# A change to a kernel

A Trainium2 kernel in raw Bass. Each change is traced through the code before it is run; then its result is given, and at the end why.

## The inputs

From the reference program:

~~~python
D_MODEL = 1024
BATCH = 1
SEQ = 256
DEPTH = 2
HEAD_DIM = 64
MIX_WIDTH = D_MODEL
FOX_HEADS = MIX_WIDTH // (4 * HEAD_DIM)
MOBA_HEADS = MIX_WIDTH // (4 * HEAD_DIM)
RWKV_HEADS = MIX_WIDTH // (2 * HEAD_DIM)
FOX_WIDTH = FOX_HEADS * HEAD_DIM
MOBA_WIDTH = MOBA_HEADS * HEAD_DIM
RWKV_WIDTH = RWKV_HEADS * HEAD_DIM
RWKV_DECAY_LORA = 64
RWKV_ICLR_LORA = 64
RWKV_GATE_LORA = 160
RWKV_GN_EPS = 64e-5
FOX_IN = 3 * FOX_WIDTH + FOX_HEADS
MOBA_IN = 3 * MOBA_WIDTH
RWKV_IN = 3 * RWKV_WIDTH + RWKV_DECAY_LORA + RWKV_ICLR_LORA + RWKV_GATE_LORA
IN_WIDTH = FOX_IN + MOBA_IN + RWKV_IN
FOX_QBLOCK = 128
MOBA_BLOCK = 256
MOBA_TOPK = 3
MOBA_QCHUNK = 32
ROPE_THETA = 500000.0
ROPE_DIM = HEAD_DIM // 4
FFN_DIM = 2816
MEM_LEN = 256
XATTN_HEADS = 4
XATTN_HEAD_DIM = 128
XATTN_WIDTH = XATTN_HEADS * XATTN_HEAD_DIM
NORM_EPS = 1e-6
CONV_WIDTH = 512
CONV_KSIZE = 3
ATTN_HEADS = 8
ATTN_WIDTH = ATTN_HEADS * HEAD_DIM
IDX_HEADS = 8
IDX_DIM = 64
INDEX_TOPK = 256
Q_BLOCK = 128
def setup_inputs(seed=0):
    out = dict(first_inputs(seed))
    for name, value in second_inputs(seed + 1).items():
        if name != "x":
            out[name + "_2"] = value
    return out
def setup_inputs(seed=0):
    import zlib
    import numpy as np
    out = dict(_drawn_inputs(seed))
    spreads = {}
    factors = {'ffn1_norm': 2.978,
     'fox_q_gain': 8.0,
     'fox_k_gain': 8.0,
     'moba_q_gain': 8.0,
     'moba_k_gain': 8.0,
     'rwkv_k_k': 4.614,
     'rwkv_ln_w': 4.202,
     'rwkv_ln_b': 3.519,
     'xattn_norm': 8.0,
     'xattn_mem_norm': 8.0,
     'xattn_q_gain': 8.0,
     'xattn_k_gain': 8.0,
     'ffn2_norm': 3.615,
     'q_norm_g_2': 29.268,
     'k_norm_g_2': 32.713,
     'norm_g_2': 2.811,
     'pool_scale_2': 8.0}
    for name, (base, spread) in spreads.items():
        noise = np.random.default_rng([zlib.crc32(name.encode()), seed]).standard_normal(out[name].shape)
        drawn = base * np.exp(spread * noise) if base else spread * noise
        out[name] = __import__('jax').numpy.asarray(drawn.astype(out[name].dtype))
    for name, factor in factors.items():
        out[name] = (out[name] * factor).astype(out[name].dtype)
    return out
~~~

## The kernel

This version passes the check below. Parts that the changes do not touch are left out, as marked.

~~~python
import numpy as np
import concourse.bass as bass
from concourse import mybir
F32 = mybir.dt.float32
F32R = mybir.dt.float32r
BF16 = mybir.dt.bfloat16
I32 = mybir.dt.int32
ACT = mybir.ActivationFunctionType
ALU = mybir.AluOpType
AX = mybir.AxisListType.X
P = 128
S = 256
NT = S // P
D = 1024
DEPTH = 2
# ... lines 16 to 19 left out
HD = 64
# ... lines 21 to 44 left out
    same = (s // 64) == (t // 64)
# ... lines 46 to 83 left out
    def mark(self, ins, *what):
        self.n += 1
        if self.known:
            assert self.values[what] == self.n, what
        else:
            assert what not in self.values, what
            self.values[what] = self.n
        ins.then_inc(self.sem, 1)
# ... lines 92 to 95 left out
SIGNALS = ("split_hi", "split_lo", "unit_used",
           "turned", "turned_hi", "turned_lo", "squares", "mean_square", "rstd",
           "tile_done", "silu", "h_ready", "h_turned", "ht_hi", "ht_lo", "x_done", "z_act", "z_dve", "z_act1",
           "rw_pe", "rw_act", "rw_dve", "rw_pool", "at_pe", "at_act", "at_dve", "at_pool",
           "kv_pe", "kv_act", "kv_dve", "kv_pool", "xa_pe", "xa_act", "xa_dve", "xa_pool",
           "sp_pe", "sp_act", "sp_dve", "sp_pool", "cv_pe", "cv_act", "cv_dve", "merge", "cleared")
class Program:
    def __init__(self, nc, a, values, known):
# ... lines 104 to 112 left out
        self.rw_pe, self.rw_act, self.rw_dve, self.rw_pool = s["rw_pe"], s["rw_act"], s["rw_dve"], s["rw_pool"]
        self.at_pe, self.at_act, self.at_dve, self.at_pool = s["at_pe"], s["at_act"], s["at_dve"], s["at_pool"]
# ... lines 115 to 139 left out
        self.PS = nc.alloc_psum_tensor("ps", [P, 8 * 512], F32)
        self.places1()
        self.places2()
    def bank(self, b, n=512, nb=1):
        return self.PS[:, b * 512:b * 512 + (n if nb == 1 else nb * 512)]
    def c(self, name):
        o, n = COFF[name]
        return self.C[:, o:o + n]
# ... lines 148 to 156 left out
    def places1(self):
# ... lines 158 to 163 left out
        self.AR, self.BK = self.mem(2, 4, S), self.mem(2, 4, S)
# ... lines 165 to 168 left out
        self.LM = self.BK.rearrange("p a h k -> p (a h k)")[:, 0:3 * S].rearrange("p (i k) -> p i k", i=3)
        self.ZR = self.E2
        self.MK = self.mem(NT, 8, 4, HD)
        t2 = self.mem(2048)
        self.T2 = [[t2[:, 512 * (2 * t + g):512 * (2 * t + g + 1)].rearrange("p (a h c) -> p a h c", a=2, h=4)
# ... lines 174 to 187 left out
        self.LF, self.LN = (sm[:, o:o + 8].rearrange("p (t h) -> p t h", t=NT) for o in (176, 184))
        self.part = sm[:, 192:196]
        self.nrm, self.wc = sm[:, 208:224], sm[:, 224:240].rearrange("p (h c) -> p h c", h=4)
        self.bonus, self.var, self.MU = ([sm[:, o + 8 * t:o + 8 * t + 8] for t in range(NT)] for o in (240, 256, 272))
        self.bonus2 = sm[:, 240:256]
        two = lambda x: x.rearrange("p (h k) -> p h k", h=2)
        turned = hsg.rearrange("p a t b -> p (a t b)")
        self.mQK = turned.rearrange("p (h k) -> p h k", h=4)
        self.aQT = {True: self.mem(2, S), False: self.mQK[:, 0:2, :]}
        self.aKT = {True: self.mem(2, S), False: self.mQK[:, 2:4, :]}
        mk = self.MK.rearrange("p t h a c -> p (t h a c)")
        four = lambda x: x.rearrange("p (h k) -> p h k", h=4)
        self.aSB = {(True, 0): four(mk[:, 0:512]), (True, 1): four(mk[:, 512:1536]), (False, 0): four(mk[:, 1536:2048]),
                    (False, 1): self.E2}
# ... lines 202 to 207 stand in the diff
        self.kKT = both[:, 0:1024].rearrange("p (h k) -> p h k", h=4)
        self.kV = both[:, 1024:2048].rearrange("p (t d) -> p t d", t=NT)
        self.kK, self.ktmp = hsg.rearrange("p a t b -> p a (t b)"), xn[:, 0:1024]
        end, self.top = self.top, self.wide
        self.xQT, self.xSQ = self.mem(4, S), self.mem(4, S)
        self.xP = [self.mem(2, S) for i in range(4)]
        self.xPT = [self.mem(4 * P) for i in range(4)]
        self.xrq, self.xmx, self.xsm, self.xev = sm[:, 0:8], sm[:, 8:16], sm[:, 32:40], sm[:, 40:42]
        assert self.top <= end - 3072
    def places2(self):
# ... lines 218 to 259 left out
    def act_split(self, n=1):
        act = self.nc.scalar
        for _ in range(n):
# ... lines 263 to 268 left out
            self.split_hi.mark(act.activation(self.weights(self.whi, u), self.weights(self.raw, u), ACT.Copy), u)
# ... lines 270 to 278 left out
    def pe_unit(self, jobs, ahi, alo, late=(), late_at=1, midway=None, between=None):
# ... lines 280 to 283 left out
        for n, (out, kk, kt, t, start) in enumerate(jobs):
# ... lines 285 to 292 left out
            pe.matmul(out, a_h, hi, start=start, stop=False, skip_group_check=True)
            pe.matmul(out, a_h, lo, start=False, stop=False, skip_group_check=True)
            last = pe.matmul(out, a_l, hi, start=False, stop=True, skip_group_check=True)
# ... lines 296 to 299 left out
    def pe_unit_turned(self, n, blocks):
# ... lines 301 to 304 left out
        for kk in range(2):
            kt = 2 * n + kk
            for out, c, w, first in blocks:
                hi, lo = self.whi[i][:, kk, c:c + w], self.wlo[i][:, kk, c:c + w]
                pe.matmul(out, hi, self.AHI[:, kt, :], start=first and kt == 0, stop=False, skip_group_check=True)
                pe.matmul(out, hi, self.ALO[:, kt, :], start=False, stop=False, skip_group_check=True)
                last = pe.matmul(out, lo, self.AHI[:, kt, :], start=False, stop=True, skip_group_check=True)
        self.unit_used.mark(last, u)
    def pe_gemm(self, banks, nk, kt0=0, width=512, key=None, first=True, late=(), units=None):
        pe = self.nc.tensor
        for u in range(nk // 2) if units is None else units:
# ... lines 316 to 321 left out
    def pe_turn(self, key, cols, banks, ready, kt0=0):
        pe = self.nc.tensor
        for k, src in enumerate(cols):
            pe.wait_ge(*ready[k * len(ready) // len(cols)])
# ... lines 326 to 389 left out
    def tiles(self, src, n=8, skip=0):
# ... lines 391 to 572 left out
    def act_cols(self, blk, l, g, unit, dst, col, bank, width=512, func=ACT.Copy):
# ... lines 574 to 577 left out
    def act_cols1(self, blk, l, g, unit, dst, col, bank, width=512, func=ACT.Copy):
# ... lines 579 to 582 left out
    def dve_cols(self, blk, l, g, unit, dst, col, bank, width=512):
# ... lines 584 to 616 left out
        m.mark(dve.tensor_tensor(x1, x1, cb, ALU.mult), key, "products")
# ... lines 618 to 641 left out
    def pe_probs(self, key, nh, nkt, SB, banks, m, ma, md):
        pe = self.nc.tensor
        todo = [(h, k) for h in range(nh) for k in range(nkt)]
        for g in range(len(todo) // 4):
            pe.wait_ge(*ma(key, "exp", todo[4 * g + 3][0]))
# ... lines 647 to 664 left out
    def dve_recip(self, key, nh, sm, ma, m):
        dve = self.nc.vector
        dve.wait_ge(*ma(key, "exp", nh - 1))
# ... lines 668 to 685 left out
    def act_mix_squares(self, l):
        act = self.nc.scalar
        for h in range(2):
            cols = slice(h * 512, (h + 1) * 512)
# ... lines 690 to 707 left out
    def act_mix_spread(self, l):
        act = self.nc.scalar
        act.wait_ge(*self.rw_pe("rms", l))
# ... lines 711 to 722 left out
    def pv(self, at, i, w=P):
# ... lines 724 to 775 left out
    def pe_rw_lora(self, l):
# ... lines 777 to 784 left out
        for i in range(4):
            ins = pe.matmul(self.half((6, 7), i), W[0:64, 2, i * P:(i + 1) * P], self.LM[0:64, 2, :], start=True, stop=True,
                            skip_group_check=True)
# ... lines 788 to 792 left out
    def act_rw_lora(self, l):
        act, m = self.nc.scalar, self.rw_act
        for t in range(NT):
            act.wait_ge(*self.rw_pe("w", l, t))
            m.mark(act.activation(self.SGW[:, t, :], self.bank(4 + t), ACT.Sigmoid), "w", l, t)
        act.wait_ge(*self.rw_pe("a", l))
        for i in range(4):
            m.mark(act.activation(self.AT[:, i, :], self.half((6, 7), i), ACT.Sigmoid, bias=self.pv(PV_A0, i)), "a", l, i)
        act.wait_ge(*self.rw_pe("forget", l))
        m.mark(act.activation(self.Z[:, :, ZF:ZF + 4], self.bank(1)[:, S:S + 8].rearrange("p (t h) -> p t h", t=NT),
                              ACT.Copy), "forget", l)
    def pe_rw_cum(self, l, t):
        pe = self.nc.tensor
        pe.wait_ge(*(self.rw_act("a", l, 3) if t else self.rw_act("w", l, 1)))
        for i in range(4):
            ins = pe.matmul(self.half((4 + 2 * t, 5 + 2 * t), i), self.SGW[:, t, i * P:(i + 1) * P], self.c("cums"),
                            start=True, stop=True, skip_group_check=True)
        self.rw_pe.mark(ins, "cum", l, t)
    def act_rw_decay(self, l, t):
        act, m = self.nc.scalar, self.rw_act
        src = self.bank(4 + 2 * t, nb=2).rearrange("p (h x) -> p h x", h=4)
        ts = slice(t * P, (t + 1) * P)
        act.wait_ge(*self.rw_pe("cum", l, t))
        m.mark(act.activation(self.E1[:, :, ts], src[:, :, 0:P], ACT.Exp), "exp cum", l, t)
        m.mark(act.activation(self.E2[:, :, ts], src[:, :, 0:P], ACT.Exp, scale=-1.0), "exp -cum", l, t)
        m.mark(act.activation(self.E3[:, :, ts], src[:, :, P:2 * P], ACT.Exp), "exp before", l, t)
        if t:
            act.wait_ge(*self.rw_act("exp cum", l, 1))
            m.mark(act.activation(self.wc, self.E1.rearrange("p h (c x) -> p h c x", c=4)[:, :, :, HD - 1], ACT.Copy),
# ... lines 822 to 832 left out
    def pe_rw_length(self, l):
        pe = self.nc.tensor
        pe.wait_ge(*self.rw_act("exp before", l, 1))
        pe.wait_ge(*self.rw_act("square", l, 3))
        for t in range(NT):
            for i in range(4):
                o = 8 * t + 2 * i
                ins = pe.matmul(self.bank(6)[:, o:o + 2], self.SQ[:, i, t * P:(t + 1) * P], self.c("ones64"), start=True,
                                stop=True, skip_group_check=True)
        self.rw_pe.mark(ins, "square sum", l)
    def dve_rw_length(self, l):
        dve = self.nc.vector
        dve.wait_ge(*self.rw_pe("square sum", l))
# ... lines 846 to 850 left out
    def pe_rw_spread(self, l):
        pe = self.nc.tensor
        pe.wait_ge(*self.rw_pool("length", l))
        pe.wait_ge(*self.at_dve(("fox", l, 0), "out"))
        for t in range(NT):
            for h in range(8):
                po = HD * (h % 2)
                ins = pe.matmul(self.half((6, 7), h // 2)[po:po + HD, t * P:(t + 1) * P],
                                self.nrm[:, 8 * t + h:8 * t + h + 1].to_broadcast([P, HD]), self.c("ident"), start=True,
                                stop=True, skip_group_check=True)
        self.rw_pe.mark(ins, "spread", l)
    def dve_rw_rates(self, l):
        dve, m = self.nc.vector, self.rw_dve
        dve.wait_ge(*self.rw_act("rate", l, 3))
        dve.wait_ge(*self.rw_act("exp -cum", l, 1))
        m.mark(dve.tensor_tensor(self.BK[:, 1], self.KA, self.E2, ALU.mult), "rate e", l)
        m.mark(dve.tensor_tensor(self.AT, self.AT, self.E2, ALU.mult), "a e", l)
    def dve_rw_keys_k(self, l):
# ... lines 869 to 871 left out
        m.mark(dve.tensor_tensor(self.BK[:, 1], self.BK[:, 1], self.KT, ALU.mult), "k w", l)
    def dve_rw_keys(self, l):
        dve, m = self.nc.vector, self.rw_dve
        A, B, K = self.AR[:, 0], self.BK[:, 0], self.KT
        dve.wait_ge(*self.rw_pe("spread", l))
# ... lines 877 to 882 left out
        dve.wait_ge(*self.rw_act("exp before", l, 1))
# ... lines 884 to 890 left out
    def dve_rw_queries(self, l):
        dve, m = self.nc.vector, self.rw_dve
        dve.wait_ge(*self.rw_act("exp cum", l, 1))
        dve.wait_ge(*m("mixed", "r", l, 3))
        m.mark(dve.tensor_tensor(self.AR[:, 1], self.RT, self.E1, ALU.mult), "r w", l)
    def act_rw_bonus(self, l):
        act = self.nc.scalar
        act.wait_ge(*self.rw_dve("r w", l))
        for i in range(4):
            self.rw_act.mark(act.activation(self.RT[:, i, :], self.RT[:, i, :], ACT.Copy, scale=self.pv(PV_RK, i)),
# ... lines 901 to 906 left out
    def dve_rw_end(self, l, part):
        dve, m = self.nc.vector, self.rw_dve
        wc = self.wc.unsqueeze(3).to_broadcast([P, 4, 4, HD])
        c4 = lambda x: x.rearrange("p h (c x) -> p h c x", c=4)
        dve.wait_ge(*self.rw_act("whole", l))
        if part == 0:
            dve.wait_ge(*m("a w", l))
            m.mark(dve.tensor_tensor(c4(self.E3), c4(self.BK[:, 0]), wc, ALU.mult), "b end", l)
        else:
            dve.wait_ge(*m("k w", l))
            m.mark(dve.tensor_tensor(c4(self.E2), c4(self.BK[:, 1]), wc, ALU.mult), "k end", l)
    def pe_rw_by_token(self, l, name, src, banks, need):
# ... lines 919 to 921 left out
        for t in range(NT):
            for i in range(4):
                ins = pe.transpose(self.bank(banks[t])[:, i * P:(i + 1) * P], src[:, i, t * P:(t + 1) * P], self.c("ident"))
            self.rw_pe.mark(ins, "by token", name, l, t)
    def act_rw_by_token(self, l, name, dst, banks):
        act = self.nc.scalar
        for t in range(NT):
            act.wait_ge(*self.rw_pe("by token", name, l, t))
            self.rw_act.mark(act.activation(dst[:, t, :], self.bank(banks[t]), ACT.Copy), "by token", name, l, t)
    def pe_rw_products(self, l, t, part):
        pe, m = self.nc.tensor, self.rw_pe
        if t == 0 and part[0] == 0:
            for what in ("a w", "k w", "r w"):
# ... lines 935 to 960 stand in the diff
    GROUPS4 = ((0, 0), (0, 1), (1, 0), (1, 1))
    def x4(self, t, g):
        return self.bank(4 + 2 * t + g, 4 * HD).rearrange("p (h c) -> p h c", h=4)
    def t4(self, t, g):
        return self.bank(4 + 2 * t + g)[:, 4 * HD:8 * HD].rearrange("p (h c) -> p h c", h=4)
    def b4(self, n):
        return self.c(n).unsqueeze(1).to_broadcast([P, 4, HD])
    def pe_rw_inv0(self, l):
        pe = self.nc.tensor
        for t, g in self.GROUPS4:
            pe.wait_ge(*self.rw_dve("masked", l, 1, 2 * t + g))
            for i in range(4):
                for c in range(2):
                    cols = slice(t * P + c * HD, t * P + (c + 1) * HD)
                    ins = pe.matmul(self.x4(t, g)[c * HD:(c + 1) * HD, i, :], self.AR[HD * g:HD * (g + 1), 0, i, cols],
                                    self.BK[HD * g:HD * (g + 1), 0, i, cols], start=True, stop=True, skip_group_check=True)
            self.rw_pe.mark(ins, "inv0", l, t, g)
    def dve_rw_inv0(self, l, groups):
        dve, m = self.nc.vector, self.rw_dve
        for t, g in groups:
            T = self.T2[t][g]
            dve.wait_ge(*m("masked", l, t, 2 + g))
            m.mark(dve.tensor_tensor(T[:, 0], self.MK[:, t, g::2, 0, :], self.b4("lowT0"), ALU.mult), "TIT 0", l, t, g)
            dve.wait_ge(*self.rw_pe("inv0", l, t, g))
            m.mark(dve.tensor_tensor(T[:, 1], self.x4(t, g), self.b4("low0"), ALU.mult), "TI 0", l, t, g)
            eye = self.c("ident64").unsqueeze(1).to_broadcast([P, 8, HD])
# ... lines 987 to 989 left out
    def pe_rw_level(self, l, lv):
        pe, m = self.nc.tensor, self.rw_pe
        for t, g in self.GROUPS4:
            pe.wait_ge(*self.rw_dve("T", l, t, g, lv - 1))
            for i in range(4):
                for c in range(2):
                    co = slice(c * HD, (c + 1) * HD)
                    ins = pe.matmul(self.x4(t, g)[co, i, :], self.MK[co, t, 2 * i + g, 0, :], self.T2[t][g][co, 1, i, :],
                                    start=True, stop=True, skip_group_check=True)
            m.mark(ins, "level x", l, t, g, lv)
        for t, g in self.GROUPS4:
            T, X = self.T2[t][g], self.XG[t][g]
            pe.wait_ge(*self.rw_dve("X", l, t, g, lv))
            for i in range(4):
                for c in range(2):
                    co = slice(c * HD, (c + 1) * HD)
                    ins = pe.matmul(self.x4(t, g)[co, i, :], X[co, i, :], T[co, 0, i, :], start=True, stop=True,
                                    skip_group_check=True)
                    if lv < 5:
                        ins = pe.matmul(self.t4(t, g)[co, i, :], T[co, 0, i, :], X[co, i, :], start=True, stop=True,
                                        skip_group_check=True)
            m.mark(ins, "level", l, t, g, lv)
    def dve_rw_level(self, l, lv):
        dve, m = self.nc.vector, self.rw_dve
        for t, g in self.GROUPS4:
            dve.wait_ge(*self.rw_pe("level x", l, t, g, lv))
            m.mark(dve.tensor_tensor(self.XG[t][g], self.x4(t, g), self.b4(f"low{lv}"), ALU.mult), "X", l, t, g, lv)
        for t, g in self.GROUPS4:
            n = 2 if lv < 5 else 1
            T = self.T2[t][g][:, 0:n].rearrange("p a h c -> p (a h c)")
            dve.wait_ge(*self.rw_pe("level", l, t, g, lv))
# ... lines 1021 to 1023 left out
    def pool_rw_clear(self, l):
        pool = self.nc.gpsimd
        pool.wait_ge(*self.rw_pe("by token", "b", l, 1))
        self.rw_pool.mark(pool.memset(self.ST, 0.0), "clear", l)
    def pe_rw_rhs(self, l, t, c):
        pe, m = self.nc.tensor, self.rw_pe
        co, cols = slice(c * HD, (c + 1) * HD), slice(t * P + c * HD, t * P + (c + 1) * HD)
        first = t == 0 and c == 0
        if c == 0:
# ... lines 1033 to 1038 left out
            for h in range(8):
                hc = slice(h * HD, (h + 1) * HD)
                for both in (slice(0, HD), slice(HD, P)):
                    ins = pe.matmul(self.bank(4)[both, hc], self.MK[both, t, h, 2, :], self.VAL[both, t, hc],
                                    start=h == 0, stop=False, skip_group_check=True)
        if not first:
            pe.wait_ge(*self.rw_before(l, t, c))
            for i in range(4):
                ins = pe.matmul(self.bank(4)[co, i * P:(i + 1) * P], self.AR[:, 0, i, cols], self.ST[:, i, :],
                                start=False, stop=True, skip_group_check=True)
        m.mark(ins, "rhs", l, t, c)
    def pe_rw_early(self, l, t, c):
        pe = self.nc.tensor
        co, cols = slice(c * HD, (c + 1) * HD), slice(t * P + c * HD, t * P + (c + 1) * HD)
        if t == 0 and c == 0:
            pe.wait_ge(*self.rw_act("by token", "k", l, 1))
        for h in range(8 if t == 0 or c == 0 else 0):
            hc, po, i = slice(h * HD, (h + 1) * HD), HD * (h % 2), h // 2
            pe.matmul(self.bank(6)[po:po + HD, i * HD:(i + 1) * HD], self.KWE[co, t, hc], self.VAL[co, t, hc],
                      start=h < 2, stop=False, skip_group_check=True)
        for h in range(8 if c == 0 else 0):
            hc = slice(h * HD, (h + 1) * HD)
            for both in (slice(0, HD), slice(HD, P)):
                pe.matmul(self.bank(7)[both, hc], self.MK[both, t, h, 3, :], self.VAL[both, t, hc], start=h == 0,
                          stop=False, skip_group_check=True)
        if t or c:
            for i in range(4):
                pe.matmul(self.bank(7)[co, i * P:(i + 1) * P], self.AR[:, 1, i, cols], self.ST[:, i, :], start=False,
                          stop=False, skip_group_check=True)
    def pe_rw_u(self, l, t, c):
        pe, co = self.nc.tensor, slice(c * HD, (c + 1) * HD)
        pe.wait_ge(*self.rw_act("rhs", l, t, c))
        for h in range(8):
            hc = slice(h * HD, (h + 1) * HD)
            ins = pe.matmul(self.bank(5)[co, hc], self.T2[t][h % 2][co, 0, h // 2, :], self.RHS[co, hc], start=True,
                            stop=True, skip_group_check=True)
        self.rw_pe.mark(ins, "u", l, t, c)
    def pe_rw_state(self, l, t, c):
        pe, co = self.nc.tensor, slice(c * HD, (c + 1) * HD)
        pe.wait_ge(*self.rw_act("u", l, t, c))
        if t == 0 or c == 0:
            for h in range(8):
                hc, po, i = slice(h * HD, (h + 1) * HD), HD * (h % 2), h // 2
                ins = pe.matmul(self.bank(6)[po:po + HD, i * HD:(i + 1) * HD], self.BWE[co, t, hc], self.U[co, hc],
                                start=False, stop=True, skip_group_check=True)
            self.rw_pe.mark(ins, "state", l, t, c)
        for h in range(8):
            hc = slice(h * HD, (h + 1) * HD)
            ins = pe.matmul(self.bank(7)[co, hc], self.MK[co, t, h, 1, :], self.U[co, hc], start=False, stop=True,
                            skip_group_check=True)
        self.rw_pe.mark(ins, "y", l, t, c)
    def act_rw_chunk_rhs(self, l, t, c):
        act, co = self.nc.scalar, slice(c * HD, (c + 1) * HD)
        act.wait_ge(*self.rw_pe("rhs", l, t, c))
        self.rw_act.mark(act.activation(self.RHS[co, :], self.bank(4)[co, :], ACT.Copy), "rhs", l, t, c)
    def act_rw_chunk_u(self, l, t, c):
        act, co = self.nc.scalar, slice(c * HD, (c + 1) * HD)
        act.wait_ge(*self.rw_pe("u", l, t, c))
# ... lines 1097 to 1103 left out
    def dve_rw_chunk(self, l, t, c):
# ... lines 1105 to 1108 left out
        dve.wait_ge(*self.rw_pe("state", l, t, c))
        ps = self.bank(6, 256).rearrange("p (h d) -> p h d", h=4)
        for g in range(2):
            po = slice(HD * g, HD * (g + 1))
# ... lines 1113 to 1127 left out
    def act_rw_bonus_out(self, l, b):
        act = self.nc.scalar
        act.wait_ge(*self.rw_pe("bonus", l))
# ... lines 1131 to 1136 left out
    def act_rw_gate(self, l, t, b):
        act = self.nc.scalar
        act.wait_ge(*self.rw_pe("gate", l, t))
        self.rw_act.mark(act.activation(self.G[:, t, :], self.bank(b), ACT.Copy), "gate", l, t)
    def pool_rw_out(self, l, t):
# ... lines 1142 to 1147 left out
        pool.wait_ge(*self.rw_pe("gate", l, 1))
# ... lines 1149 to 1156 left out
    def dve_rw_centre(self, l, t):
        dve, m, MU = self.nc.vector, self.rw_dve, self.MU[t]
        h3 = lambda x: x.rearrange("p (h d) -> p h d", h=8)
        dve.wait_ge(*self.rw_pe("y", l, t, 1))
# ... lines 1161 to 1197 left out
    def act_at_squares(self, l, q):
# ... lines 1199 to 1201 left out
        if not q:
            act.wait_ge(*self.at_dve("sum", l, True))
        self.at_act.mark(act.activation(self.asq.rearrange("p (t c) -> p t c", t=NT), self.at_columns(q), ACT.Square),
                         "squares", l, q)
    def dve_at_norm(self, l, q):
        dve, m, sm = self.nc.vector, self.at_dve, self.at_lengths(q)
        dve.wait_ge(*self.at_act("squares", l, q))
# ... lines 1209 to 1211 left out
    def pool_at_norm(self, l, q):
        self.pool_power(("length", l, q), self.at_lengths(q), self.at_pool, self.at_dve("mean", l, q))
    def dve_at_scale(self, l, q):
        dve, m, x = self.nc.vector, self.at_dve, self.at_columns(q)
# ... lines 1216 to 1219 left out
        m.mark(dve.tensor_tensor(x4, x4, sm.unsqueeze(3).to_broadcast([P, NT, 8, HD]), ALU.mult), "scaled", l, q)
        dve.wait_ge(*m.last())
        dve.wait_ge(self.d_rows, 16 * (l + 1))
        m.mark(dve.tensor_tensor(x, x, self.rows[:, gain:gain + 512].unsqueeze(1).to_broadcast([P, NT, 512]), ALU.mult),
               "gained", l, q)
    def dve_at_rope(self, l, q):
        dve, m = self.nc.vector, self.at_dve
# ... lines 1227 to 1229 left out
        cb, sb = (self.CS[:, :, i, :].unsqueeze(2).to_broadcast([P, NT, 4, 8]) for i in range(2))
        v = self.atmp.rearrange("p (a t h d) -> p a t h d", a=3, t=NT, h=4)
        dve.wait_ge(*self.at_act("sin"))
# ... lines 1233 to 1236 left out
        m.mark(dve.tensor_tensor(x1, x1, cb, ALU.mult), "products", l, q)
# ... lines 1238 to 1244 left out
    def dve_angles(self):
        dve, m, pos = self.nc.vector, self.at_dve, self.SM[:, 296:298]
# ... lines 1247 to 1262 left out
        for i, part in enumerate(TWO_PI):
            dve.wait_ge(*m.last())
            m.mark(dve.scalar_tensor_tensor(ang, n, -part, ang, ALU.mult, ALU.add), "less", i)
# ... lines 1266 to 1269 left out
    def act_angles(self):
        act = self.nc.scalar
        ang, n = self.angles()
        act.wait_ge(*self.at_dve("angles"))
        self.at_act.mark(act.activation(self.CS, ang, ACT.Sin), "sin")
    def dve_at_tables(self, l, part):
        dve, m = self.nc.vector, self.at_dve
        f, ab = self.forget()
        if part == 0:
            fb = self.rows[:, R_FB:R_FB + 4].unsqueeze(1).to_broadcast([P, NT, 4])
# ... lines 1280 to 1284 left out
        else:
            dve.wait_ge(*self.at_act("log", l))
# ... lines 1287 to 1290 left out
            m.mark(dve.tensor_scalar(self.LN, self.LF, -1.0, None, ALU.mult), "log f", l)
    def act_at_tables(self, l):
        act, m = self.nc.scalar, self.at_act
        f, ab = self.forget()
        act.wait_ge(*self.at_dve("f abs", l))
        m.mark(act.activation(ab, ab, ACT.Exp, scale=-1.0), "exp", l)
        act.wait_ge(*m.last())
        m.mark(act.activation(ab, ab, ACT.Ln, bias=1.0), "log", l)
    def vbank(self, fox, qt):
        return 7 if fox else 2 if qt else 3
    def pe_mo_turn(self, l, t):
        pe = self.nc.tensor
        if t == 0:
            pe.wait_ge(*self.at_dve("roped", l, False))
            pe.wait_ge(*self.rw_dve("kk", l, 3))
        else:
            pe.wait_ge(*self.at_act(("turn", l, False, 0)))
        for i, src in enumerate((ZQ + 256, ZQ + 384, ZK + 256, ZK + 384)):
            ins = pe.transpose(self.bank(6)[:, i * P:(i + 1) * P], self.Z[:, t, src:src + P], self.c("ident"))
        self.at_pe.mark(ins, ("turn", l, False, t))
    def act_mo_turn(self, l, t):
        self.act_turn_plain(("turn", l, False, t), self.mQK[:, :, t * P:(t + 1) * P], 4, 6,
                            self.at_pe(("turn", l, False, t)), self.at_act)
    def pe_at_turn(self, l, t):
        pe = self.nc.tensor
        if t == 0:
            pe.wait_ge(*self.at_dve("gained", l, False))
            for sem, value in self.z_done(l, 3):
                pe.wait_ge(sem, value)
        for i, src in enumerate((ZQ, ZK)):
            if t:
                pe.wait_ge(*self.at_act(("turn", l, True, i)))
            self.pe_turn_plain(("turn", l, True, 2 * t + i), self.Z[:, t, src:src + 256], 2, 2 + i, self.at_pe)
    def act_at_turn(self, l, t):
        for i, dst in enumerate((self.aQT[True], self.aKT[True])):
            self.act_turn_plain(("turn", l, True, 2 * t + i), dst[:, :, t * P:(t + 1) * P], 2, 2 + i,
# ... lines 1327 to 1338 stand in the diff
                pe.wait_ge(*self.at_dve(self.akey(l, False, 0), "out"))
# ... lines 1340 to 1355 stand in the diff
        nk, scale = P * (qt + 1), float(HD) ** -0.5
        mask = self.c("causal").unsqueeze(1).to_broadcast([P, 2, P])
        dve.wait_ge(*m.last())
        dve.wait_ge(*self.at_pe(key, "scores"))
        if qt and not fox:
            dve.wait_ge(*self.rw_dve("mixed", "v", l, 3))
        for g in range(2):
            ps, dst = self.bank(2 + g).rearrange("p (s k) -> p s k", s=2), SB[:, g::2, :]
            m.mark(dve.scalar_tensor_tensor(dst[:, :, nk - P:nk], ps[:, :, nk - P:nk], scale, mask, ALU.mult, ALU.add),
                   key, "masked", g)
# ... lines 1366 to 1368 left out
    def act_at_exp(self, l, fox, qt):
        key = self.akey(l, fox, qt)
        self.act_exp(key, 4, self.aSB[fox, qt], self.SM[:, 32:36], self.SM[:, 48:52], self.at_act,
                     self.at_dve(key, "shift"))
    def pe_at_probs(self, l, fox, qt):
        self.pe_probs(self.akey(l, fox, qt), 4, qt + 1, self.aSB[fox, qt], (2, 3), self.at_pe, self.at_act, self.at_dve)
    def act_at_probs(self, l, fox, qt):
        self.act_probs(self.akey(l, fox, qt), 4 * (qt + 1), self.aPT[fox, qt], (2, 3), self.at_pe, self.at_act)
    def dve_at_probs(self, l, fox, qt):
        key = self.akey(l, fox, qt)
        self.dve_recip(key, 4, self.SM[:, 48:52], self.at_act, self.at_dve)
        self.dve_probs(key, 4 * (qt + 1), self.aPT[fox, qt], (2, 3), self.at_pe, self.at_dve)
    def pe_at_values(self, l, fox, qt):
        off = ZV + self.aq(fox)
        before = {(True, 0): self.rw_act("exp before", l, 1), (True, 1): self.rw_dve("kk", l, 3),
                  (False, 0): self.at_dve(("moba", l, 0), "masked", 1)}
        if (fox, qt) in before:
            self.nc.tensor.wait_ge(*before[fox, qt])
        self.pe_values(self.akey(l, fox, qt), 4, HD, qt + 1, self.aPT[fox, qt],
                       lambda h, k: self.Z[:, k, off + h * HD:off + (h + 1) * HD], self.vbank(fox, qt), self.at_pe, self.at_act,
                       self.at_dve)
    def dve_at_values(self, l, fox, qt):
        off = ZQ + self.aq(fox)
        self.dve_values(self.akey(l, fox, qt), 4, HD, self.Z[:, qt, off:off + 256], self.SM[:, 48:52], self.vbank(fox, qt),
                        self.at_pe, self.at_dve)
    def pe_kv_turn(self, l, k0, n):
        pe = self.nc.tensor
        if k0 == 0:
            pe.wait_ge(self.d_mem, 16 * (l + 1))
            pe.wait_ge(*self.at_dve(("moba", l, 1), "out"))
# ... lines 1399 to 1407 left out
    def act_kv_squares(self, l):
        self.nc.scalar.wait_ge(*self.rw_pe("square sum", l))
# ... lines 1410 to 1413 left out
    def pe_kv(self, l, part, u):
        pe, n, b = self.nc.tensor, u, 0 if part else 2
        if u == 0:
            pe.wait_ge(*self.turned_lo(("mem", l), 7))
            if part:
# ... lines 1419 to 1421 left out
    def act_kv(self, l, part):
        act, m, b = self.nc.scalar, self.kv_act, 0 if part else 2
        if part == 0:
            act.wait_ge(*self.rstd(("mem", l)))
        act.wait_ge(*self.unit_used(self.unit(l, "kv") + 4 * part + 3))
        for t in range(NT):
            m.mark(act.activation((self.kV if part else self.kK)[:, t, :], self.bank(b + t), ACT.Copy, scale=self.rs(1, t)),
                   "v" if part else "k", l, t)
    def dve_kv_norm(self, l, part):
        dve, x, sm, m = self.nc.vector, self.kK.rearrange("p t c -> p (t c)"), self.SM[:, 400:408], self.kv_dve
        if part == 0:
# ... lines 1433 to 1448 left out
    def pe_xa_scores(self, l, i):
        pe, (hp, t) = self.nc.tensor, self.PAIRS[i]
        pe.wait_ge(*(self.xa_act("q", l) if hp else self.xa_dve("q", l)))
# ... lines 1452 to 1454 left out
        for n in range(2):
            h = 2 * hp + n
            ins = pe.matmul(self.bank(4 + i)[:, n * S:(n + 1) * S], self.xQT[:, h, t * P:(t + 1) * P], self.kKT[:, h, :],
                            start=True, stop=True, skip_group_check=True)
        self.xa_pe.mark(ins, "scores", l, i)
    def pe_xa_length(self, l, hp):
        pe = self.nc.tensor
        pe.wait_ge(*self.xa_act("square", l, hp))
        for t in range(NT):
            for n in range(2):
                o = 4 * hp + 2 * t + n
                ins = pe.matmul(self.bank(2 + hp)[:, o:o + 1], self.xSQ[:, 2 * hp + n, t * P:(t + 1) * P],
                                self.c("cum")[:, P:P + 1], start=True, stop=True, skip_group_check=True)
        self.xa_pe.mark(ins, "length", l, hp)
# ... lines 1469 to 1480 left out
    def pe_xa_values(self, l, i):
        pe, (hp, t) = self.nc.tensor, self.PAIRS[i]
# ... lines 1483 to 1485 left out
        pe.wait_ge(*(self.xa_act("moved", l, i) if hp else self.xa_dve("moved", l, i)))
        for n in range(2):
            h = 2 * hp + n
            for k in range(NT):
                ins = pe.matmul(self.bank(hp)[:, n * S + t * P:n * S + (t + 1) * P], self.kV[:, k, h * P:(h + 1) * P],
                                self.xPT[i][:, (2 * n + k) * P:(2 * n + k + 1) * P], start=k == 0, stop=k == NT - 1,
                                skip_group_check=True)
        self.xa_pe.mark(ins, "values", l, i)
    def pe_xo(self, l, h, half, between=None):
        pe = self.nc.tensor
        pe.wait_ge(*self.turned_lo(("xo", l), half))
        if half == 0:
            pe.wait_ge(*self.xa_act("exp", l, 2 * h + 1, 1))
# ... lines 1499 to 1526 left out
        act, (hp, t) = self.nc.scalar, self.PAIRS[i]
# ... lines 1528 to 1537 left out
    def act_xo(self, l, hp):
        act = self.nc.scalar
        act.wait_ge(*self.xa_pe("values", l, 2 * hp + 1))
# ... lines 1541 to 1551 left out
        two = lambda x, hp: x[:, 2 * hp:2 * hp + 2, :]
# ... lines 1553 to 1555 left out
        for hp in range(2):
# ... lines 1557 to 1569 left out
    def dve_xa_length(self, l, hp):
        dve, o = self.nc.vector, 4 * hp
        four = lambda x: x[:, o:o + 4].rearrange("p (t n) -> p t n", t=NT)
        dve.wait_ge(*self.xa_pe("length", l, hp))
# ... lines 1574 to 1583 left out
    def dve_xa_probs(self, l, i):
        dve, m, sm = self.nc.vector, self.xa_dve, self.xsm[:, 2 * i:2 * i + 2]
        dve.wait_ge(*self.xa_act("exp", l, i, 1))
        m.mark(dve.reciprocal(sm, sm), "whole", l, i)
        dve.wait_ge(*m.last())
        m.mark(dve.tensor_tensor(self.xP[i], self.xP[i], sm.unsqueeze(2).to_broadcast([P, 2, S]), ALU.mult), "probs", l, i)
# ... lines 1590 to 1593 left out
    def dve_xo(self, l, hp):
        dve = self.nc.vector
        dve.wait_ge(*self.turned_hi(("xo", l), hp))
        self.turned_lo.mark(dve.tensor_tensor(self.ALO[:, 2 * hp:2 * hp + 2, :],
                                              self.bank(hp).rearrange("p (k s) -> p k s", k=2),
                                              self.AHI[:, 2 * hp:2 * hp + 2, :].bitcast(F32), ALU.subtract), ("xo", l), hp)
# ... lines 1600 to 1632 left out
    def pool_xa(self, l):
        pool = self.nc.gpsimd
        for hp in range(2):
            x = self.xrq[:, 4 * hp:4 * hp + 4]
            pool.wait_ge(*self.xa_dve("length", l, hp))
            self.xa_pool.mark(pool.tensor_tensor(x, x, self.minus_half[:, 0:4], ALU.pow), "power", l, hp)
# ... lines 1639 to 1641 left out
    def unit2(self, l, stage):
        first = {"p": 0, "outs": 69, "w_o": 81}
# ... lines 1644 to 1657 left out
    def act_z(self, l, g):
        act = self.nc.scalar
        act.wait_ge(*self.unit_used(self.z_unit(l, g)))
        self.z_act.mark(act.activation(self.Z[:, 0, 512 * (g - 1):512 * g], self.bank(self.ZB[g][0]), ACT.Copy,
# ... lines 1662 to 1687 left out
    def pe_mix(self, l):
# ... lines 1689 to 1699 left out
        next(queries)
        self.pe_rw_cum(l, 0)
        self.pe_rw_cum(l, 1)
        for n in range(4):
            next(keys)
        for n in range(4):
            next(values)
        for sem, value in self.z_done(l, 2):
            pe.wait_ge(sem, value)
        self.pe_rw_cols(l, 0, (0, 1))
# ... lines 1710 to 1715 stand in the diff
        pe.wait_ge(*self.rw_act("exp before", l, 0))
        self.pe_rw_cols(l, 0, (4, 5))
        self.pe_rw_cols(l, 1, (4, 5))
        self.pe_at_probs(l, True, 0)
        self.pe_rw_length(l)
        self.pe_at_values(l, True, 0)
        self.pe_at_scores(l, True, 1)
        self.pe_rw_spread(l)
        self.pe_rw_cols(l, 2, (4, 5))
        self.pe_rw_cols(l, 3, (4, 5))
# ... lines 1726 to 1798 left out
    def act_mix(self, l):
# ... lines 1800 to 1819 left out
        self.act_at_tables(l)
        if l == 0:
            self.act_angles()
        self.act_split(1)
        self.act_rw_rates(l)
        self.act_split(1)
        self.act_z(l, 2)
        self.act_at_squares(l, False)
        self.act_split(4)
        self.act_z(l, 3)
        self.act_split(2)
# ... lines 1831 to 1836 stand in the diff
        self.act_at_exp(l, True, 0)
        self.act_split(2)
        self.act_at_probs(l, True, 0)
        self.act_at_exp(l, True, 1)
        self.act_split(1)
        self.act_mo_turn(l, 0)
        self.act_at_probs(l, True, 1)
        self.act_rw_mix(l, "r", self.RT, PV_OMR)
        self.act_split(2)
        self.act_mo_turn(l, 1)
        self.act_split(1)
# ... lines 1848 to 2092 left out
    def dve_turn_pairs(self, key, x, nh, part=0):
# ... lines 2094 to 2102 left out
            m.mark(dve.tensor_tensor(x1, x1, c, ALU.mult), key, "products")
# ... lines 2104 to 2179 left out
    def sp_rows(self, qt, h):
        nk, first = P * (qt + 1), HD * (h % 2)
        bank, slot = (4 + h % 2, h // 2) if qt == 0 else (4 + 2 * (h // 4) + h % 2, (h // 2) % 2)
        return self.bank(bank)[:, slot * nk:(slot + 1) * nk], first
    def pe_sp_scores(self, l, qt, index):
        pe = self.nc.tensor
        nk, qs = P * (qt + 1), slice(qt * P, (qt + 1) * P)
# ... lines 2187 to 2194 left out
        for h in range(8):
            out, po = self.sp_rows(qt, h)
            B = self.sIKT if index else self.sKT[:, h // 2, :]
            ins = pe.matmul(out, A[po:po + HD, h // 2, qs], B[po:po + HD, 0:nk], start=True, stop=True,
                            skip_group_check=True)
        self.sp_pe.mark(ins, "index" if index else "scores", l, qt)
    def sp_banks(self, qt):
        nk = P * (qt + 1)
# ... lines 2203 to 2209 left out
        for n, (ps, sb) in enumerate(self.sp_banks(qt)):
# ... lines 2211 to 2227 left out
    def dve_sp_top(self, l, qt, n):
        dve, m, nk = self.nc.vector, self.sp_dve, P * (qt + 1)
# ... lines 2230 to 2245 left out
        for n, (ps, sb) in enumerate(self.sp_banks(qt)):
# ... lines 2247 to 2319 left out
    def pe_pool_band(self, l, half):
# ... lines 2321 to 2326 left out
        for g in range(2 * half, 2 * half + 2):
            o, x = (g % 2) * S, self.slot["pu"][:, :, g * P:(g + 1) * P]
            pe.matmul(self.bank(3)[:, o:o + BAND], x[:, 0], self.band[:, g, 0:BAND], start=g % 2 == 0, stop=False,
                      skip_group_check=True)
            ins = pe.matmul(self.bank(3)[:, o + P:o + S], x[:, 1], self.band[:, g, BAND:], start=False, stop=True,
                            skip_group_check=True)
# ... lines 2333 to 2474 left out
    def pe_block2(self, l):
        pe = self.nc.tensor
        before = (DEPTH - 1, "ffn2") if l == 0 else (l - 1, "out")
# ... lines 2478 to 2793 left out
    def act_load_rows(self, l):
# ... lines 2795 to 2799 left out
        act.dma_start(self.rows, a["rows1"][l].to_broadcast([P, R_N])).then_inc(self.d_rows, 16)
# ... lines 2801 to 2808 left out
    def act_load2(self, l):
# ... lines 2810 to 2818 left out
        act.dma_start(self.rows2, a["rows2"][l].to_broadcast([P, Q_N])).then_inc(self.d_rows2, 16)
# ... lines 2820 to 2898 left out
    both = np.stack([w_in[:, :FFN].reshape(D, NJ, 256), w_in[:, FFN:].reshape(D, NJ, 256)], 2)
    both = both.reshape(4, 2, P, NJ, 512).transpose(3, 0, 2, 1, 4).reshape(NJ, 4, P, 1024)
# ... lines 2901 to 2942 left out
        at = {"iq": 4096, "k": 2560, "q": 2048, "v": 3072, "pu": 4680, "pg": 5192, "cc": 512, "cx": 1024, "cb": 0,
              "cg": 1536, "ag": 3584}
# ... lines 2945 to 2975 left out
~~~

## The check

Each version is built for the chip and then run in the instruction-level simulator with its race detector on. The run must end, and the outputs must be finite and agree with the reference within bounds. A version can fail by a data race, a semaphore race, a deadlock, NaN or inf, wrong values, a read of memory that it has not written, or a refusal by the build. The simulator fills memory that was never written with NaN and refuses most reads of bytes that still belong to an earlier tile. The race detector takes semaphore waits and drains, with what follows from them, as order. Queue order serves between TensorE's matmuls and transposes, except in the row-tile case below; on another engine it does not order a compute instruction's write after an earlier compute instruction's read, whatever the distance. It also counts as data races, when nothing orders them, two engines on one PSUM bank and 32-partition quadrant, reads included; two matmuls from different row tiles of one tiling mode into one bank and quadrant; and two Pool instructions in which different Q7 cores both read or both write the same 16 partitions, the cores being counted from each operand's start partition. A wait on an engine's compute instruction covers its earlier compute instructions. Most reads of SBUF or PSUM bytes last written under another tensor's name are refused, padding included.

## Change 1, to the kernel above

~~~diff
--- before.py
+++ after.py
@@ -202,6 +202,7 @@
         self.aPT = {(True, 0): mk[:, 2048:2560], (True, 1): mk[:, 2560:3584], (False, 0): mk[:, 3584:4096],
                     (False, 1): flat(self.E3)}
         self.asq, self.atmp = t2[:, 0:1024], t2[:, 1024:1216]
+        self.CR = t2[:, 1536:1536 + S]
         self.R = t2[:, 1280:1280 + S]
         self.MEM = self.mem(NT, D)
         both = self.MEM.rearrange("p t d -> p (t d)")
@@ -935,26 +936,28 @@
                 pe.wait_ge(*self.rw_dve(what, l))
             pe.wait_ge(*self.at_act(("turn", l, False, 1)))
             pe.wait_ge(*self.at_dve(("fox", l, 1), "out"))
-        for n in part:
-            h0 = (0, 1, 4, 5)[n]
-            po = HD * (h0 % 2)
+        for pair in range(part[0] // 2, part[-1] // 2 + 1):
             if t:
-                pe.wait_ge(*self.rw_dve("masked", l, 0, n))
+                for n in (2 * pair, 2 * pair + 1):
+                    pe.wait_ge(*self.rw_dve("masked", l, 0, n))
             for i in range(2):
-                for c in range(2):
-                    cols = slice(t * P + c * HD, t * P + (c + 1) * HD)
-                    for a in range(2):
-                        ins = pe.matmul(self.bank(4 + n)[c * HD:(c + 1) * HD, i * 256 + a * P:i * 256 + (a + 1) * P],
-                                        self.BK[po:po + HD, a, h0 // 2 + i, cols],
-                                        self.AR[po:po + HD, 0:2, h0 // 2 + i, cols],
-                                        start=True, stop=True, skip_group_check=True)
-            m.mark(ins, "products", l, t, n)
+                for a in range(2):
+                    for c in range(2):
+                        cols = slice(t * P + c * HD, t * P + (c + 1) * HD)
+                        for odd in range(2):
+                            po = HD * odd
+                            ins = pe.matmul(self.bank(4 + 2 * pair + odd)[c * HD:(c + 1) * HD,
+                                                                          i * 256 + a * P:i * 256 + (a + 1) * P],
+                                            self.BK[po:po + HD, a, 2 * pair + i, cols],
+                                            self.AR[po:po + HD, 0:2, 2 * pair + i, cols],
+                                            start=True, stop=True, skip_group_check=True)
+            m.mark(ins, "products", l, t, pair)
     def dve_rw_products(self, l, t, part):
         dve = self.nc.vector
         mask = self.c("mask4").unsqueeze(1).to_broadcast([P, 2, 256])
         for n in part:
             h0 = (0, 1, 4, 5)[n]
-            dve.wait_ge(*self.rw_pe("products", l, t, n))
+            dve.wait_ge(*self.rw_pe("products", l, t, n // 2))
             self.rw_dve.mark(dve.tensor_tensor(self.MK[:, t, h0:h0 + 3:2].rearrange("p h a c -> p h (a c)"),
                                                self.bank(4 + n).rearrange("p (h x) -> p h x", h=2), mask, ALU.mult),
                              "masked", l, t, n)
@@ -1327,12 +1330,26 @@
                                 self.at_pe(("turn", l, True, 2 * t + i)), self.at_act)
     def akey(self, l, fox, qt):
         return ("fox" if fox else "moba", l, qt)
+    def pe_at_logs(self, l):
+        pe = self.nc.tensor
+        pe.wait_ge(*self.at_dve("log f", l))
+        pe.wait_ge(*self.at_act(("turn", l, True, 0)))
+        for st in range(NT):
+            for h in range(4):
+                ins = pe.matmul(self.bank(2)[32 * h:32 * h + 32, S + st * P:2 * S],
+                                self.LN[:, st, h:h + 1].to_broadcast([P, 32]), self.c("cum")[:, st * S + st * P:(st + 1) * S],
+                                start=st == 0, stop=st == 1, skip_group_check=True)
+        self.at_pe.mark(ins, "logs", l)
+    def act_at_logs(self, l):
+        act = self.nc.scalar
+        act.wait_ge(*self.at_pe("logs", l))
+        self.at_act.mark(act.activation(self.CR, self.bank(2)[:, S:2 * S], ACT.Copy), "logs", l)
     def pe_at_scores(self, l, fox, qt):
         pe, key = self.nc.tensor, self.akey(l, fox, qt)
         nk, qs = P * (qt + 1), slice(qt * P, (qt + 1) * P)
         pe.wait_ge(*self.at_act(("turn", l, fox, 3 if fox else 1)))
         if fox:
-            pe.wait_ge(*self.at_dve("log f", l))
+            pe.wait_ge(*self.at_act("logs", l))
         if qt:
             pe.wait_ge(*self.at_act(self.akey(l, fox, 0), "moved", 0))
             if not fox:
@@ -1340,16 +1357,16 @@
         elif not fox:
             pe.wait_ge(*self.at_act(self.akey(l, True, 1), "moved", 0))
             pe.wait_ge(*self.at_dve(self.akey(l, True, 1), "moved", 1))
-        for h in range(4):
-            hp, po = h // 2, HD * (h % 2)
-            out = self.bank(2 + h % 2)[:, hp * S:hp * S + nk]
-            ins = pe.matmul(out, self.aQT[fox][po:po + HD, hp, qs], self.aKT[fox][po:po + HD, hp, 0:nk], start=True,
-                            stop=not fox, skip_group_check=True)
-            if fox:
-                for st in range(qt + 1):
-                    ins = pe.matmul(out[:, st * P:nk], self.LN[:, st, h:h + 1].to_broadcast([P, P]),
-                                    self.c("cum")[:, st * S + st * P:st * S + nk], start=False, stop=st == qt,
-                                    skip_group_check=True)
+        for hp in range(2):
+            outs = [self.bank(2 + odd)[:, hp * S:hp * S + nk] for odd in range(2)]
+            for odd in range(2):
+                po = HD * odd
+                ins = pe.matmul(outs[odd], self.aQT[fox][po:po + HD, hp, qs], self.aKT[fox][po:po + HD, hp, 0:nk],
+                                start=True, stop=not fox, skip_group_check=True)
+            for odd in range(2 if fox else 0):
+                r = 32 * (2 * hp + odd)
+                ins = pe.matmul(outs[odd], self.c("cum")[r:r + 1, P:S], self.CR[r:r + 1, 0:nk], start=False, stop=True,
+                                skip_group_check=True)
         self.at_pe.mark(ins, key, "scores")
     def dve_at_scores(self, l, fox, qt):
         dve, m, key, SB = self.nc.vector, self.at_dve, self.akey(l, fox, qt), self.aSB[fox, qt]
@@ -1710,6 +1727,7 @@
         self.pe_rw_cols(l, 1, (0, 1))
         self.pe_at_turn(l, 0)
         self.pe_rw_cols(l, 2, (0, 1))
+        self.pe_at_logs(l)
         self.pe_at_turn(l, 1)
         self.pe_rw_cols(l, 3, (0, 1))
         self.pe_at_scores(l, True, 0)
@@ -1831,6 +1849,7 @@
         self.act_at_turn(l, 0)
         self.act_split(1)
         self.act_at_turn(l, 1)
+        self.act_at_logs(l)
         self.act_split(1)
         self.act_rw_mix(l, "k", self.KT, PV_OMK)
         self.act_rw_keys(l)
~~~

### Trace

1. Hunks, in order.
 - `places1`: new `self.CR = t2[:, 1536:1792]`, a view of `t2`.
 - `pe_rw_products` / `dve_rw_products`: loops by pair, banks 4–7, `products` marked per pair.
 - New `pe_at_logs` / `act_at_logs`: bank 2 columns 256–511, then `CR`; marks `at_pe("logs")` and `at_act("logs")`.
 - `pe_at_scores`: banks 2 and 3. The `LN` products become one K=1 matmul per head on `CR`, and the wait becomes `at_act("logs")`.
 - `pe_mix`: logs between the two `pe_at_turn` calls. `act_mix`: logs after the second `act_at_turn`.

2. Bytes of `CR`. `T2[t][g]` covers `512*(2t+g)`, so `CR` lies in `T2[1][1]` (1536–2047). `asq` ends at 1024, `atmp` at 1216, and `R` is 1280–1535. Can DVE overwrite `CR` before the fox-1 scores read it? The write "TIT 0" of (1,1) waits on `masked` l,1,3, which waits on `products`. PE issues those after `at_dve(("fox", l, 1), "out")`, so PE's scores are complete. In layer 1, ACT writes `CR` behind `at_pe("logs", 1)`, after layer 0's `pe_rw_u` reads of `T2` on PE. DVE's `T` writes preceded those reads by waits. No second tensor name arises, since both are slices of `t2`. Other users of `t2` in the left-out lines cannot be judged.

3. Products, heads and banks. Old n = 0,1,2,3 gave h0 = 0,1,4,5, po = 0,64,0,64 and slices `h0 // 2 + i` = 0,1 / 0,1 / 2,3 / 2,3. New pair 0 gives slices 0,1 into banks 4 (po 0) and 5 (po 64). Pair 1 gives slices 2,3 into banks 6 and 7. The numbers agree. Each bank takes one row tile only: even banks rows 0–63, odd banks rows 64–127. Adjacent matmuls of different row tiles therefore hit different banks.

4. Products, waits. DVE waits on `n // 2`; the mark comes after both banks of the pair, and a wait covers earlier instructions. For t=1, both `masked` l,0,2·pair and 2·pair+1 are awaited before either bank is rewritten. Each DVE `masked` of t=0 needs only `products` of t=0, so no cycle comes from this pair. The callers' `part` tuples are left out; a whole pair per call fits the loop, and a split pair would mark one key twice. The printed lines do not show such a split.

5. Logs, shapes. For st=0 and h=0..3, output is partitions 32h–32h+31, columns 256–511, with N = 256 from `cum[:, 0:256]`. For st=1, output columns are 384–511 with `cum[:, 384:512]`, N = 128. The stationary operand is [128, 32]. The Trainium skill allows column tiles at 0/32/64/96. `start` at st=0 clears bits in quadrant h only, and st=1 adds to bits set there. No group clears another's quadrant.

6. Does bank 2 collide? Before: `pe_at_turn(l, 0)` waits on all of `z_done(l, 3)`. Turn 0 fills bank 2 columns 0–255, and logs waits on `at_act(("turn", l, True, 0))`, so that read is over. After: PE goes straight to turn 2 in bank 2 while the log rows stand there. ACT reads the logs only after `act_at_turn(l, 1)`, which waits on turns 2 and 3. PE then writes banks 0 and 1 in `pe_rw_cols(l, 3, (0, 1))`, and the scores wait on `at_act("logs")`. PE thus makes no bank-2 write during the read.

7. Turn 2 may clear written-bits in bank 2 while the logs sit in columns 256–511. By the Trainium skill's PSUM page only bits are cleared and unwritten bytes stay readable, so ACT copies the true rows.

8. Deadlock? PE now waits on `log f` before `pe_at_turn(l, 1)` rather than before the scores. `log f` needs `at_act("log")`, and `act_at_tables` comes before `act_z(l, 2)`. ACT's turn 0 does not need logs. DVE's place for `dve_at_tables(l, 1)` is left out; no printed line makes it need turn 2 or 3.

9. Values. The old sum added `LN[s]·cum[s,k]` identically to every query. `CR[32h, k]` is that sum: st=0 for k < 256, plus st=1 for k ≥ 128. For qt=0, `CR[r, 0:128]` holds st=0 alone, as before. The stationary operand `cum[r, 128:256]` must be ones. `pe_xa_length` already takes `c("cum")[:, P:P + 1]` to sum squares, and the prefix block is all ones for keys past 127. Head 2hp+odd reads row 32·(2hp+odd) and writes bank 2+odd, half hp: correct.

10. Operands of the new matmul: both start at partition r = 0, 32, 64 or 96, K = 1, M = 128, N = 128 or 256. The Trainium skill's tiling rule admits these starts. `CR` is filled on all 128 partitions, and the wait precedes PE's read. `start=False` adds to the QK product just written; the QK of hp=1 clears bank bits only after hp=0 is complete.

11. Row tiles in the scores. Sequence: QK rows 0–63 to bank 2, QK rows 64–127 to bank 3, log r=0 to bank 2, log r=32 to bank 3; then QK 0–63 to bank 2, QK 64–127 to bank 3, log r=64 to bank 2, log r=96 to bank 3. Do r=0 and r=64, both of the 32-row mode, meet in bank 2 and the same quadrants? They do share them, but with 64-row matmuls between. QK rows 0–63 of hp=1 covers the array rows of r=0, so it follows that matmul.

12. What remains is whether log r=64 is ordered after the QK of rows 0–63 in bank 2, and r=32 after the QK of rows 64–127 in bank 3. Their rows are disjoint and their modes differ (64-row against 32-row). The stated bank race concerns different row tiles of one tiling mode. Within every run of one mode, the two tiles hit different banks. The Trainium skill does say that matmuls start and complete in program order, but it leaves row-tile writes in one bank to software, and it does not say how a change of mode orders them. This stays open, with queue order the likelier reading.

13. Weighing: values, waits, PSUM bits and aliasing close. The riskiest access is the K=1 matmul adding into a bank written from other rows; grouping `for odd in range(2)` by mode keeps same-mode neighbours in separate banks. The forecast is a pass, with a row-tile data race as the main alternative.

Verdict before the run: it passes the check (chance of passing: 66 in 100).

### Result

The version failed with a data race.

~~~text
PsumBankConflict: PSUM bank conflict (core 0): PE WRITE(ps) and the earlier PE WRITE(ps) both use PSUM bank 2, partitions 0-31, and nothing orders them: the earlier instruction is PE instruction #1217 and engine PE is only synchronized with PE instructions through #1190. PSUM collision: two Tensor Engine matmuls from different row tiles (stationary operands at SBUF partitions 0 and 64, tiling mode 32x128) write the same PSUM bank quadrant (partitions 0-127 and 0-127) without ordering. The PE array runs different row tiles of one tiling mode concurrently; on trn2 this is NRT error 1004 (PSUM_COLLISION) at 4 or more fp32 columns per matmul and silently wrong sums at 1-2 columns.
Prior Instruction I-1432 :  PE Matmult out=[dt.float32@ps_set+1024:[[4096, 128], [1, 128]]] in=[dt.float32@arena_set+27244:[[31048, 1], [1, 128]], dt.float32@const_tables_set+514:[[1930, 1], [1, 128]]] start_tensor_calc=False stop_tensor_calc=True tile_size=(32, 128) tile_position=(0, 0) 
Current Instruction I-1436 :  PE Matmult out=[dt.float32@ps_set+1280:[[4096, 128], [1, 128]]] in=[dt.float32@arena_set+2014316:[[31048, 1], [1, 128]], dt.float32@const_tables_set+124034:[[1930, 1], [1, 128]]] start_tensor_calc=False stop_tensor_calc=True tile_size=(32, 128) tile_position=(64, 0) 
~~~

## Trying a fix

Both writes in the message are log products of `pe_at_scores` at qt 0. The earlier, PE #1217 (I-1432), has `r = 0` and writes bank 2 from column 0; the current, I-1436, has `r = 64` (64 * 31048 + 27244 = 2014316) and writes bank 2 from column 256. Both cover all quadrants in mode 32x128, at positions (0, 0) and (64, 0). PE is synchronized only through #1190. Step 11 took the 64-row QK between them for order; it is none for the detector. The line `r = 32 * (2 * hp + odd)` set this off, and bank 3 has the same slip with 32 and 96. A repair must keep each bank on one row tile without adding a wait. Placing heads 0, 2 in rows 0-63 and heads 1, 3 in rows 64-127, then selecting with `ident` over 64 rows, matches the QK tiles.

~~~diff
--- before.py
+++ after.py
@@ -1337,5 +1337,6 @@
         for st in range(NT):
             for h in range(4):
-                ins = pe.matmul(self.bank(2)[32 * h:32 * h + 32, S + st * P:2 * S],
+                r = HD * (h % 2) + 32 * (h // 2)
+                ins = pe.matmul(self.bank(2)[r:r + 32, S + st * P:2 * S],
                                 self.LN[:, st, h:h + 1].to_broadcast([P, 32]), self.c("cum")[:, st * S + st * P:(st + 1) * S],
                                 start=st == 0, stop=st == 1, skip_group_check=True)
@@ -1365,7 +1366,8 @@
                                 start=True, stop=not fox, skip_group_check=True)
             for odd in range(2 if fox else 0):
-                r = 32 * (2 * hp + odd)
-                ins = pe.matmul(outs[odd], self.c("cum")[r:r + 1, P:S], self.CR[r:r + 1, 0:nk], start=False, stop=True,
-                                skip_group_check=True)
+                po = HD * odd
+                r = po + 32 * hp
+                ins = pe.matmul(outs[odd], self.c("ident")[po:po + HD, r:r + 1].to_broadcast([HD, P]),
+                                self.CR[po:po + HD, 0:nk], start=False, stop=True, skip_group_check=True)
         self.at_pe.mark(ins, key, "scores")
     def dve_at_scores(self, l, fox, qt):
~~~

Every score matmul into bank 2 now reads rows 0-63 and every one into bank 3 rows 64-127, all in 64-row mode, so no bank meets two row tiles. Column r of `ident` picks row r of `CR`, whose 128 rows are all written and should be finite. Signals, waits and space are unchanged. The risk is a second fault that the early stop hid, above all a left-out user of `t2` or a left-out caller of the paired products. Chance of passing: 82 in 100.

The patched version passed the check.

The run confirms that with one 64-row tile per score bank the race is gone and the copied rows give right values; nothing was run on a chip. The patch cures the fault and adds no order. It gives up the K = 1 form, since each log product now reads 64 rows. "A repair must keep each bank on one row tile" is too strong: an explicit wait between the two tiles would also order them.

## Why change 1 failed

The deciding rule comes from the check and the message: different row tiles of one tiling mode in one bank and quadrant need an order that queue order does not give.

Before the change the log products took K = 128 from `self.LN`, so each score bank met only one 64-row tile besides full-height matmuls. The Trainium skill's PSUM page reports error 1004 for such writes that coincide. Whether these would coincide, with other matmuls between them, was not tried.

The trace in hindsight. Step 11 reached the exact pair and dropped it: "QK rows 0–63 of hp=1 covers the array rows of r=0, so it follows that matmul." That QK does not cover the rows of r=64, and the check grants no queue order across row tiles of one tiling mode in one bank and quadrant. No semaphore wait stands between the two logs in `pe_at_scores`.

Step 12 then looked only at cross-mode pairs and tested "Within every run of one mode", a limit the rule does not contain. Its fallback on program order concerned those cross-mode pairs, which the message does not report.

Step 13 counts the waits as closed, which is false for this pair: no wait orders it. Keeping same-mode neighbours in separate banks does not reach two tiles that are further apart in the queue. The main alternative in step 13 was the right class, ranked second.

To carry over. When a change makes matmuls read only part of the array's rows, at several start partitions, list for each PSUM bank every row tile of each mode that writes it. Two different tiles of one mode that share a bank and quadrant need an explicit order, whatever other matmuls stand between them in the queue.
